# mLSTM cell phase: head-output transposes moved to the PSUM banks of the inter-chunk product, and the per-chunk order on TensorE, ScalarE and VectorE rearranged

A Trainium2 kernel in raw Bass, reviewed for correctness before it was run.

## The reference

~~~python
import math
import jax, jax.numpy as jnp
from jax import lax
import numpy as np
D_MODEL = 1024
BATCH = 1
SEQ = 512
DEPTH = 2
MIX_W = 768
XATT_HEADS = 4
XATT_DH = 64
XATT_W = XATT_HEADS * XATT_DH
MEM_LEN = 256
CONV_K = 3
ML_HEADS = 6
ML_DH = MIX_W // ML_HEADS
CHUNK = 128
D_IN_CONV = 3 * MIX_W + XATT_W
D_IN_MLSTM = 4 * MIX_W + 2 * ML_HEADS + XATT_W
N_CONV = (DEPTH + 1) // 2
N_MLSTM = DEPTH // 2
N_EXPERTS = 32
N_GROUPS = 8
EXPERTS_PER_GROUP = N_EXPERTS // N_GROUPS
TOP_K = 2
D_FF = 512
MOE_BLOCK = 128
ALPHA = (2.0 * DEPTH) ** 0.25
BETA = (8.0 * DEPTH) ** -0.25
LN_EPS = 1e-5
kernel_name = "hybrid_conv_mlstm_xattn_moe_deepnorm"
def layer_norm(x, g, b):
    xf = x.astype(jnp.float32)
    mu = jnp.mean(xf, axis=-1, keepdims=True)
    var = jnp.mean(jnp.square(xf - mu), axis=-1, keepdims=True)
    return ((xf - mu) * lax.rsqrt(var + LN_EPS) * g + b).astype(x.dtype)
def conv_mixer(x, w_in, conv_w):
    proj = x @ w_in
    bg = proj[..., :MIX_W]
    cg = proj[..., MIX_W:2 * MIX_W]
    xin = proj[..., 2 * MIX_W:3 * MIX_W]
    q_mem = proj[..., 3 * MIX_W:]
    u = cg * xin
    seq = u.shape[1]
    up = jnp.pad(u, ((0, 0), (CONV_K - 1, 0), (0, 0)))
    c = (conv_w[0] * up[:, 0:seq] + conv_w[1] * up[:, 1:seq + 1] + conv_w[2] * up[:, 2:seq + 2])
    return bg * c, q_mem
def mlstm_cell(q, k, v, log_i, log_f):
    nb, nh, seq, dh = q.shape
    nc = seq // CHUNK
    q = q.reshape(nb, nh, nc, CHUNK, dh)
    k = k.reshape(nb, nh, nc, CHUNK, dh)
    v = v.reshape(nb, nh, nc, CHUNK, dh)
    log_i = log_i.reshape(nb, nh, nc, CHUNK)
    log_f = log_f.reshape(nb, nh, nc, CHUNK)
    b = jnp.cumsum(log_f, axis=-1)
    g = b[..., -1]
    a = g[..., None] - b + log_i
    def step(carry, inp):
        c_st, n_st, m_st = carry
        kc, vc, ac, gc = inp
        m_new = jnp.maximum(gc + m_st, ac.max(-1))
        decay = jnp.exp(gc + m_st - m_new)
        w = jnp.exp(ac - m_new[..., None])
        c_new = decay[..., None, None] * c_st + jnp.einsum('bhl,bhld,bhle->bhde', w, kc, vc)
        n_new = decay[..., None] * n_st + jnp.einsum('bhl,bhld->bhd', w, kc)
        return (c_new, n_new, m_new), (c_st, n_st, m_st)
    init = (jnp.zeros((nb, nh, dh, dh), jnp.float32),
            jnp.zeros((nb, nh, dh), jnp.float32),
            jnp.zeros((nb, nh), jnp.float32))
    xs = (jnp.moveaxis(k, 2, 0), jnp.moveaxis(v, 2, 0), jnp.moveaxis(a, 2, 0), jnp.moveaxis(g, 2, 0))
    _, (c_prev, n_prev, m_prev) = lax.scan(step, init, xs)
    c_prev = jnp.moveaxis(c_prev, 0, 2)
    n_prev = jnp.moveaxis(n_prev, 0, 2)
    m_prev = jnp.moveaxis(m_prev, 0, 2)
    causal = jnp.tril(jnp.ones((CHUNK, CHUNK), dtype=bool))
    d = jnp.where(causal, b[..., :, None] - b[..., None, :] + log_i[..., None, :], -jnp.inf)
    inter = b + m_prev[..., None]
    m_t = jnp.maximum(d.max(-1), inter)
    s = jnp.einsum('bhcld,bhcsd->bhcls', q, k) * jnp.exp(d - m_t[..., None])
    w_inter = jnp.exp(inter - m_t)
    num = (jnp.einsum('bhcls,bhcsd->bhcld', s, v)
           + w_inter[..., None] * jnp.einsum('bhcld,bhcde->bhcle', q, c_prev))
    den = s.sum(-1) + w_inter * jnp.einsum('bhcld,bhcd->bhcl', q, n_prev)
    h = num / jnp.maximum(jnp.abs(den), jnp.exp(-m_t))[..., None]
    return h.reshape(nb, nh, seq, dh)
def mlstm_mixer(x, w_in, gate_b, norm_g):
    nb, seq, _ = x.shape
    proj = x @ w_in
    o0 = 4 * MIX_W
    def heads(t):
        return t.reshape(nb, seq, ML_HEADS, ML_DH).transpose(0, 2, 1, 3).astype(jnp.float32)
    q = heads(proj[..., 0:MIX_W])
    k = heads(proj[..., MIX_W:2 * MIX_W]) * (ML_DH ** -0.5)
    v = heads(proj[..., 2 * MIX_W:3 * MIX_W])
    o_gate = proj[..., 3 * MIX_W:4 * MIX_W]
    log_i = (proj[..., o0:o0 + ML_HEADS] + gate_b[:ML_HEADS]).astype(jnp.float32).transpose(0, 2, 1)
    log_f = jax.nn.log_sigmoid((proj[..., o0 + ML_HEADS:o0 + 2 * ML_HEADS]
                                + gate_b[ML_HEADS:]).astype(jnp.float32)).transpose(0, 2, 1)
    q_mem = proj[..., o0 + 2 * ML_HEADS:]
    h = mlstm_cell(q, k, v, log_i, log_f)
    mu = jnp.mean(h, axis=-1, keepdims=True)
    var = jnp.mean(jnp.square(h - mu), axis=-1, keepdims=True)
    h = ((h - mu) * lax.rsqrt(var + LN_EPS)).transpose(0, 2, 1, 3).reshape(nb, seq, MIX_W)
    h = (h * norm_g).astype(x.dtype)
    return jax.nn.sigmoid(o_gate) * h, q_mem
def cross_attention(q_mem, mem, w_kv):
    nb, seq, _ = q_mem.shape
    kv = mem @ w_kv
    k = kv[..., :XATT_W].reshape(nb, -1, XATT_HEADS, XATT_DH)
    v = kv[..., XATT_W:].reshape(nb, -1, XATT_HEADS, XATT_DH)
    q = q_mem.reshape(nb, seq, XATT_HEADS, XATT_DH)
    s = jnp.einsum('bshd,bmhd->bhsm', q, k).astype(jnp.float32) * (XATT_DH ** -0.5)
    p = jax.nn.softmax(s, axis=-1).astype(v.dtype)
    return jnp.einsum('bhsm,bmhd->bshd', p, v).reshape(nb, seq, XATT_W)
def grouped_moe(x2, router_w, router_b, w_gate, w_up, w_down):
    n_tok, d = x2.shape
    scores = jax.nn.sigmoid((x2 @ router_w).astype(jnp.float32))
    sel = (scores + router_b).reshape(n_tok, N_GROUPS, EXPERTS_PER_GROUP)
    group_score = lax.top_k(sel, TOP_K)[0].sum(-1)
    _, g_idx = lax.top_k(group_score, 1)
    in_group = jnp.take_along_axis(sel, g_idx[:, :, None], axis=1)[:, 0]
    _, local = lax.top_k(in_group, TOP_K)
    expert = g_idx * EXPERTS_PER_GROUP + local
    gates = jnp.take_along_axis(scores, expert, axis=1)
    gates = gates / gates.sum(-1, keepdims=True)
    n_asg = n_tok * TOP_K
    e_flat = expert.reshape(n_asg)
    tok_flat = jnp.repeat(jnp.arange(n_tok, dtype=jnp.int32), TOP_K)
    g_flat = gates.reshape(n_asg)
    counts = jax.ops.segment_sum(jnp.ones((n_asg,), jnp.int32), e_flat, num_segments=N_EXPERTS)
    padded = (counts + MOE_BLOCK - 1) // MOE_BLOCK * MOE_BLOCK
    pad_end = jnp.cumsum(padded)
    pad_start = pad_end - padded
    start = jnp.cumsum(counts) - counts
    order = jnp.argsort(e_flat)
    e_sorted = e_flat[order]
    dest = pad_start[e_sorted] + (jnp.arange(n_asg, dtype=jnp.int32) - start[e_sorted])
    n_rows = ((n_asg + MOE_BLOCK - 1) // MOE_BLOCK + N_EXPERTS) * MOE_BLOCK
    n_blocks = n_rows // MOE_BLOCK
    tok_buf = jnp.zeros((n_rows,), jnp.int32).at[dest].set(tok_flat[order])
    gate_buf = jnp.zeros((n_rows,), x2.dtype).at[dest].set(g_flat[order].astype(x2.dtype))
    block_start = jnp.arange(n_blocks, dtype=jnp.int32) * MOE_BLOCK
    block_expert = jnp.clip(jnp.searchsorted(pad_end, block_start, side='right'), 0, N_EXPERTS - 1)
    xb = x2[tok_buf].reshape(n_blocks, MOE_BLOCK, d)
    def expert_block(args):
        xblk, e = args
        h = jax.nn.silu(xblk @ w_gate[e]) * (xblk @ w_up[e])
        return h @ w_down[e]
    yb = lax.map(expert_block, (xb, block_expert)).reshape(n_rows, d)
    return jnp.zeros_like(x2).at[tok_buf].add(yb * gate_buf[:, None])
def setup_inputs(seed: int = 0) -> dict:
    key = jax.random.key(seed)
    ks = jax.random.split(key, 20)
    f32 = jnp.float32
    nrm = lambda k, s, sc: jax.random.normal(k, s, f32) * sc
    gate_i = nrm(ks[5], (N_MLSTM, ML_HEADS), 0.1)
    gate_f = jax.random.uniform(ks[6], (N_MLSTM, ML_HEADS), f32, 3.0, 6.0)
    return {
        "x": nrm(ks[0], (BATCH, SEQ, D_MODEL), 1.0),
        "mem": nrm(ks[1], (BATCH, MEM_LEN, D_MODEL), 1.0),
        "conv_w_in": nrm(ks[2], (N_CONV, D_MODEL, D_IN_CONV), D_MODEL ** -0.5),
        "conv_w": nrm(ks[3], (N_CONV, CONV_K, MIX_W), CONV_K ** -0.5),
        "mlstm_w_in": nrm(ks[4], (N_MLSTM, D_MODEL, D_IN_MLSTM), D_MODEL ** -0.5),
        "mlstm_gate_b": jnp.concatenate([gate_i, gate_f], axis=-1),
        "mlstm_norm_g": 1.0 + nrm(ks[7], (N_MLSTM, MIX_W), 0.02),
        "w_kv_mem": nrm(ks[8], (DEPTH, D_MODEL, 2 * XATT_W), D_MODEL ** -0.5),
        "w_out": nrm(ks[9], (DEPTH, MIX_W + XATT_W, D_MODEL), (MIX_W + XATT_W) ** -0.5 * BETA),
        "ln1_g": 1.0 + nrm(ks[10], (DEPTH, D_MODEL), 0.02),
        "ln1_b": nrm(ks[11], (DEPTH, D_MODEL), 0.02),
        "ln2_g": 1.0 + nrm(ks[12], (DEPTH, D_MODEL), 0.02),
        "ln2_b": nrm(ks[13], (DEPTH, D_MODEL), 0.02),
        "router_w": nrm(ks[14], (D_MODEL, N_EXPERTS), D_MODEL ** -0.5),
        "router_b": nrm(ks[15], (N_EXPERTS,), 0.01),
        "w_gate": nrm(ks[16], (DEPTH, N_EXPERTS, D_MODEL, D_FF), D_MODEL ** -0.5),
        "w_up": nrm(ks[17], (DEPTH, N_EXPERTS, D_MODEL, D_FF), D_MODEL ** -0.5),
        "w_down": nrm(ks[18], (DEPTH, N_EXPERTS, D_FF, D_MODEL), D_FF ** -0.5 * BETA),
    }
def reference(x, mem, conv_w_in, conv_w, mlstm_w_in, mlstm_gate_b, mlstm_norm_g, w_kv_mem, w_out,
              ln1_g, ln1_b, ln2_g, ln2_b, router_w, router_b, w_gate, w_up, w_down):
    nb, seq, d = x.shape
    for i in range(DEPTH):
        j = i // 2
        if i % 2 == 0:
            h_loc, q_mem = conv_mixer(x, conv_w_in[j], conv_w[j])
        else:
            h_loc, q_mem = mlstm_mixer(x, mlstm_w_in[j], mlstm_gate_b[j], mlstm_norm_g[j])
        h_mem = cross_attention(q_mem, mem, w_kv_mem[i])
        y = jnp.concatenate([h_loc, h_mem], axis=-1) @ w_out[i]
        x = layer_norm(ALPHA * x + y, ln1_g[i], ln1_b[i])
        m = grouped_moe(x.reshape(nb * seq, d), router_w, router_b,
                        w_gate[i], w_up[i], w_down[i]).reshape(nb, seq, d)
        x = layer_norm(ALPHA * x + m, ln2_g[i], ln2_b[i])
    return x
_drawn_inputs = setup_inputs
def setup_inputs(seed=0):
    import zlib
    import numpy as np
    out = dict(_drawn_inputs(seed))
    spreads = {}
    factors = {'mlstm_norm_g': 3.743}
    for name, (base, spread) in spreads.items():
        noise = np.random.default_rng([zlib.crc32(name.encode()), seed]).standard_normal(out[name].shape)
        drawn = base * np.exp(spread * noise) if base else spread * noise
        out[name] = __import__('jax').numpy.asarray(drawn.astype(out[name].dtype))
    for name, factor in factors.items():
        out[name] = (out[name] * factor).astype(out[name].dtype)
    return out
~~~

## The kernel before

This version passed the check below.

Parts that the change does not touch are left out, as marked.

~~~python
import concourse.bass as bass
from concourse import mybir
from contextlib import ExitStack
F32 = mybir.dt.float32
F32R = mybir.dt.float32r
BF16 = mybir.dt.bfloat16
I32 = mybir.dt.int32
U32 = mybir.dt.uint32
ALU = mybir.AluOpType
ACT = mybir.ActivationFunctionType
AX = mybir.AxisListType
P = 128
D_MODEL = 1024
SEQ = 512
DEPTH = 2
MIX_W = 768
XATT_HEADS = 4
XATT_DH = 64
XATT_W = XATT_HEADS * XATT_DH
MEM_LEN = 256
ML_HEADS = 6
ML_DH = MIX_W // ML_HEADS
CHUNK = 128
N_CHUNKS = SEQ // CHUNK
N_EXPERTS = 32
N_GROUPS = 8
PER_GROUP = N_EXPERTS // N_GROUPS
D_FF = 512
ALPHA = (2.0 * DEPTH) ** 0.25
LN_EPS = 1e-5
TT = SEQ // P
KT = D_MODEL // P
MT = MEM_LEN // P
BLK = 64
RING = 3
W_MAT = 4096
W_EXP = 3 * W_MAT
BIG = 1e30
# ... lines 39 to 54 left out
def build_trunk(nc, x, mem, conv_w_in, conv_w, mlstm_w_in, mlstm_gate_b, mlstm_norm_g, w_kv_mem, w_out,
                ln1_g, ln1_b, ln2_g, ln2_b, router_w, router_b, w_gate, w_up, w_down, out, stop=99):
    ctx = ExitStack()
    with ctx:
        phase_sems = []
        def sb(name, shape, dt=F32, at=ctx):
            return at.enter_context(nc.sbuf_tensor(name, shape, dt))
        def sem(name, at=ctx):
            if at is ctx:
                return ctx.enter_context(nc.semaphore(name))
            handle = nc.alloc_semaphore(name=name)
# ... lines 66 to 101 left out
        bank = [ctx.enter_context(nc.psum_tensor(f"bank{i}", [P, 512], F32)) for i in range(8)]
# ... lines 103 to 105 left out
        x1_dram = [nc.dram_tensor(f"x1_rows_{l}", [2 * SEQ, D_MODEL // 2], F32, kind="Internal").ap()
                   for l in range(DEPTH)]
        y_dram = [nc.dram_tensor(f"expert_rows_{l}", [N_EXPERTS * BLK, D_MODEL], F32, kind="Internal").ap()
# ... lines 109 to 134 left out
        class Attention:
# ... lines 136 to 168 left out
            def dve(self, dve, step, h):
# ... lines 170 to 191 left out
                else:
                    dve.wait_ge(self.valued, h + 1)
                    rows = slice(64 * (h % 2), 64 * (h % 2) + 64)
                    nc.vector.tensor_copy(headsT[rows, 6 + h // 2, :], bank[5][rows, :]).then_inc(self.out, 1)
            def act(self, act, step, h):
                if step != "S":
# ... lines 198 to 231 left out
        def std_of_tile(act, t, var_ready, std_ready):
            act.wait_ge(var_ready, t + 1)
            nc.scalar.activation(mv[:, t, 3:4], mv[:, t, 1:2], ACT.Sqrt, bias=eps_col[:, :]).then_inc(std_ready, 1)
        x2_half = halves_at("x2_half", [P, KT, SEQ], xT_at, ring_at + 4 * 2 * W_EXP)
        def conv_phase():
            ph = ExitStack()
            ph.callback(end_phase)
            with ph:
# ... lines 240 to 270 left out
                UB = 3
# ... lines 272 to 296 left out
                with nc.Block() as block:
# ... lines 298 to 328 left out
                    def _(sp):
# ... lines 330 to 342 left out
                        sp.dma_start(router_bias[:, :], router_b.unsqueeze(0).broadcast_to([P, N_EXPERTS])).then_inc(in_small, 16)
                        sp.dma_start(norm_g_sb[:, :], mlstm_norm_g[0].rearrange("(h p) -> p h", p=P), allow_slow_non_contiguous=True).then_inc(in_small, 16)
                        for j in range(2):
                            sp.dma_start(gate_bias[32 * j:32 * j + ML_HEADS, :],
# ... lines 347 to 446 left out
                    def _(dve):
# ... lines 448 to 452 left out
                        for st in split_script:
# ... lines 454 to 465 left out
                            elif kind in ("xin", "bg"):
# ... lines 467 to 478 left out
                                else:
                                    nc.vector.tensor_tensor(headsT[:, f, :], cb, o[:, :], ALU.mult).then_inc(by_dve, 1)
                                    dve.wait_ge(by_dve, 2 * f + 2)
                            if kind in [z[0] for z in units]:
                                n += 1
        def out_and_route_phase(l):
            ph = ExitStack()
            ph.callback(end_phase)
            with ph:
# ... lines 488 to 508 left out
                POS_BANK, CODE_BANK = (bank[7], bank[0]), bank[1]
# ... lines 510 to 513 left out
                with nc.Block() as block:
# ... lines 515 to 604 left out
                    def _(act):
                        act.wait_ge(in_w_out[l], 16)
                        for k in range(KT):
                            nc.scalar.copy(w_half[0][:, k, :], w_out_sb[:, k, :])
                            nc.scalar.copy(h_half[0][:, k, :], headsT[:, k, :]).then_inc(hi_ready, 1)
                        for kind, t in [("L", 0), ("L", 1), ("T", 0), ("R", 0), ("L", 2), ("T", 1), ("R", 1), ("T", 2),
                                        ("R", 2), ("L", 3), ("T", 3), ("R", 3)]:
                            if kind == "L":
                                std_of_tile(act, t, var_ready, std_ready)
                            elif kind == "T":
                                for b in range(2):
                                    act.wait_ge(turned, 2 * t + b + 1)
                                    nc.scalar.copy(xT[:, 4 * b:4 * b + 4, t * P:(t + 1) * P],
                                                   bank[4 + b][:, :].rearrange("p (k s) -> p k s", k=4)).then_inc(copied, 1)
                            elif kind == "R":
                                act.wait_ge(routed, t + 1)
                                nc.scalar.activation(score[:, t, :], bank[6][:, t * 32:(t + 1) * 32],
                                                     ACT.Sigmoid).then_inc(scored, 1)
                    @block.vector
                    def _(dve):
                        dve_chain.bind(dve)
                        then = dve_chain.then
                        V = nc.vector
# ... lines 628 to 702 left out
                        for k in range(KT):
                            dve.wait_ge(hi_ready, k + 1)
                            V.tensor_tensor(w_half[1][:, k, :], w_out_sb[:, k, :], w_half[0][:, k, :], ALU.subtract)
                            V.tensor_tensor(h_half[1][:, k, :], headsT[:, k, :], h_half[0][:, k, :],
                                            ALU.subtract).then_inc(lo_ready, 1)
                        dve.wait_ge(in_ln, 32)
# ... lines 709 to 724 left out
        def expert_phase(l):
            ph = ExitStack()
            ph.callback(end_phase)
            with ph:
# ... lines 729 to 741 left out
                X_BANK, H_BANK = bank[0], bank[1]
                GU_BANK, Y_BANK = bank[2:5], bank[5:8]
                with nc.Block() as block:
# ... lines 745 to 765 left out
                    def _(pe):
                        def turn_rows(e, j, count):
# ... lines 768 to 770 left out
                            for c in range(4):
                                last = nc.tensor.transpose(X_BANK[:, c * P:(c + 1) * P], xg[j][:, c::4], ident[:, :])
                            last.then_inc(xturned, 1)
                        def gate_up(e, j, count, first=False):
# ... lines 775 to 786 left out
                        def turn_hidden(e, j):
# ... lines 788 to 790 left out
                            for c in range(2):
                                last = nc.tensor.transpose(H_BANK[:, c * P:(c + 1) * P], hid[j][:, c::2], ident[:, :])
                            last.then_inc(hturned, 1)
                        def down(e, j, count, first=False):
# ... lines 795 to 889 left out
        def later_blocks(l, ph):
# ... lines 891 to 939 left out
            def later_pe(pe):
                def step(e, n, b):
# ... lines 942 to 948 left out
                    for t in range(TT):
                        last = nc.tensor.transpose(bank[5][:, t * P:(t + 1) * P],
                                                   gated2[:, t, :, :].rearrange("p h r -> p (h r)"), ident[:, :])
                    last.then_inc(gturned, 1)
                    pe.wait_ge(gathered, 16 * (n + 1))
                    pe.wait_ge(code_read, n + 1)
                    for c in range(4):
                        last = nc.tensor.transpose(bank[1][:, c * P:(c + 1) * P], xg[:, c::4], ident[:, :])
                    last.then_inc(xturned, 1)
                    pe.wait_ge(xcopied, n + 1)
# ... lines 959 to 968 left out
                    for c in range(2):
                        last = nc.tensor.transpose(bank[3][:, c * P:(c + 1) * P], hid[:, c::2], ident[:, :])
                    last.then_inc(hturned, 1)
                    pe.wait_ge(hcopied, n + 1)
# ... lines 973 to 996 left out
            def later_dve(dve):
                dve_chain.bind(dve)
                V = nc.vector
# ... lines 1000 to 1039 left out
        def combine_phase(l):
# ... lines 1041 to 1043 left out
            with ph:
# ... lines 1045 to 1054 left out
                with nc.Block() as block:
# ... lines 1056 to 1114 left out
                    def _(pe):
                        later_pe(pe)
                        if not last_layer:
                            for t in range(TT):
                                pe.wait_ge(normed, t + 1)
                                for b in range(2):
                                    if t:
                                        pe.wait_ge(lo_ready, 2 * t - 1 + b)
                                    for j in range(4):
                                        k = 4 * b + j
                                        last = nc.tensor.transpose(bank[b][:, j * P:(j + 1) * P],
                                                                   x_sb[:, t, k * P:(k + 1) * P], ident[:, :])
                                    last.then_inc(turned, 1)
                    @block.scalar
                    def _(act):
                        def gate_first(t):
                            act.wait_ge(fetched[t], 32)
                            nc.scalar.mul(rows[:, 2 * t, :], rows[:, 2 * t, :], gates[:, t, 0:1]).then_inc(first_gated, 1)
                        def leading(t):
                            for b in range(2):
# ... lines 1135 to 1138 left out
                        for t in range(TT):
# ... lines 1140 to 1142 left out
                            act.wait_ge(inverted, t + 1)
                            nc.scalar.activation(x_sb[:, t, :], x_sb[:, t, :], ACT.Identity, bias=mv[:, t, 3:4],
                                                 scale=mv[:, t, 2:3]).then_inc(normalized, 1)
                            if t and not last_layer:
# ... lines 1147 to 1149 left out
        def mlstm_phase():
            ph = ExitStack()
            ph.callback(end_phase)
            HD = ML_DH + 1
            with ph:
# ... lines 1155 to 1163 left out
                probsT = take(10264, 1024).rearrange("p (m t) -> p m t", m=MT)
                top_row, total_row = R1[0:ML_HEADS, 11288:11800], sb("top_next", [ML_HEADS, 1 + 2 * N_CHUNKS], at=ph)
                ogate = sb("ogate", [P, TT, MIX_W], at=ph)
                qmT = sb("qmT1", [P, 2, SEQ], at=ph)
                row_sel = sb("row_sel", [ML_HEADS, ML_HEADS, P], at=ph)
                cols = sb("cols", [P, N_CHUNKS, P], at=ph)
                vec = (sb("att_top1", [P, 8], at=ph), sb("att_sum1", [P, 4], at=ph), sb("att_inv1", [P, 4], at=ph))
                row = lambda i: headsT[0:ML_HEADS, i, :]
                in_gate, log_f, b_row, t_row, decay_out = row(0), row(1), row(2), row(3), headsT[:, 5, :]
                flat = xT[:, :, :].rearrange("p k s -> p (k s)")
                cell = lambda i, n: flat[:, i * 784:i * 784 + ML_HEADS * n].rearrange("p (h d) -> p h d", h=ML_HEADS)
                ex, S, kw, qC, state = cell(0, P), cell(1, P), cell(2, P), cell(3, HD), cell(4, HD)
                hh = qmT[:, :, :].rearrange("p j s -> p (j s)")[:, 0:ML_HEADS * P].rearrange("p (h d) -> p h d", h=ML_HEADS)
                den = sb("den", [P, ML_HEADS], at=ph)
                stat6, mv6 = sb("stat6", [P, ML_HEADS, 6], at=ph), sb("mv6", [P, ML_HEADS, 2], at=ph)
                std6 = sb("std6", [P, ML_HEADS], at=ph)
                decay = sb("decay", [P, ML_HEADS, N_CHUNKS], at=ph)
                consts, in_w = s("consts"), [s(f"in_slab{i}") for i in range(2)]
                w_hi_ready, w_lo_ready = s("w_hi"), s("w_lo")
# ... lines 1183 to 1205 left out
                for i, (kind, n) in enumerate(pieces):
                    if kind != "wide":
                        results.append((kind, n, 2 + i % 3, kind != "gates"))
                        ends.append((ends[-1] if ends else 0) + 1)
                    elif n % 4 < 3:
                        ends.append(ends[-1] + 1)
                    else:
# ... lines 1213 to 1239 left out
                with nc.Block() as block:
# ... lines 1241 to 1259 left out
                    def _(pe):
# ... lines 1261 to 1305 left out
                        read_out(pe, len(results) - 3)
                        for c in range(N_CHUNKS):
                            nc.tensor.transpose(bank[2][:, c * P:(c + 1) * P], decay_out[:, c * P:(c + 1) * P], ident[:, :])
                        for h in range(ML_HEADS):
                            last = nc.tensor.matmul(bank[3][:, h * N_CHUNKS:(h + 1) * N_CHUNKS], row_sel[:, h, :],
                                                    decay_out[0:ML_HEADS, P - 1::P], start=True, stop=True)
                        last.then_inc(cols_turned, 1)
                    @block.scalar
                    def _(act):
                        act_chain.bind(act)
                        then = act_chain.then
                        def take_out(m):
                            what, n, b, _ = results[m]
                            if what == "gates":
                                act.wait_ge(g_abs, 1)
                                then(nc.scalar.activation(t_row, t_row, ACT.Exp, scale=-1.0))
                                nc.scalar.activation(t_row, t_row, ACT.Ln, bias=1.0).then_inc(g_exp, 1)
                            elif what != "v":
                                o = bank[b]
                                act.wait_ge(projected, ended(m))
                                if what == "qm":
                                    ins = nc.scalar.copy(qmT[:, n, :], o[:, :])
                                elif what == "q":
                                    ins = nc.scalar.copy(qT[:, n, :], o[:, :])
                                elif what == "k":
                                    ins = nc.scalar.mul(kT[:, n, :], o[:, :], ML_DH ** -0.5)
                                elif what == "vo":
                                    nc.scalar.copy(v_aug[:, n, 4:6, 0:ML_DH], o[:, 0:256].rearrange("p (h d) -> p h d", h=2))
                                    ins = nc.scalar.activation(ogate[:, n, 0:256], o[:, 256:512], ACT.Sigmoid)
# ... lines 1335 to 1338 left out
                        for st in split_script:
                            kind = st[0]
                            if kind in ("S", "T", "V"):
                                att.act(act, kind, st[1])
                            elif kind == "W":
                                i = st[1]
                                raw = raw_weights(act, i)
# ... lines 1346 to 1351 left out
                                last.then_inc(w_hi_ready, 1)
                            elif kind != "wide" or st[1] % 4 == 3:
                                for _ in range(TT if kind == "wide" else 1):
                                    take_out(m)
                                    m += 1
                        act.wait_ge(m_ready, 1)
                        for c in range(N_CHUNKS):
                            z = slice(c * P, (c + 1) * P)
                            nc.scalar.activation(decay_out[0:ML_HEADS, z], top_row[:, z], ACT.Exp,
                                                 bias=total_row[:, c:c + 1], scale=-1.0)
                            nc.scalar.activation(decay_out[96:96 + ML_HEADS, z], in_gate[:, z], ACT.Exp,
                                                 bias=total_row[:, N_CHUNKS + 1 + c:N_CHUNKS + 2 + c])
                        nc.scalar.activation(decay_out[64:64 + ML_HEADS, :], b_row, ACT.Exp, scale=-1.0).then_inc(rows_ready, 1)
                    @block.vector
                    def _(dve):
                        dve_chain.bind(dve)
                        then = dve_chain.then
                        V = nc.vector
                        m = 0
                        dve.wait_ge(consts, 1)
                        for st in split_script:
                            kind = st[0]
                            if kind in ("S", "T", "V"):
                                att.dve(dve, kind, st[1])
                            elif kind == "W":
                                i = st[1]
                                raw, (hi, lo) = raw_weights(dve, i), w_half[i % 4]
# ... lines 1379 to 1381 left out
                                last.then_inc(w_lo_ready, 1)
                            elif kind == "gates":
                                o = bank[results[m][2]]
                                m += 1
# ... lines 1386 to 1394 left out
                                then(V.memset(total_row[:, 0:1], 0.0))
                                for c in range(N_CHUNKS):
                                    z = slice(c * P, (c + 1) * P)
                                    then(V.tensor_tensor_scan(b_row[:, z], t_row[:, z], log_f[:, z], 0.0, ALU.mult, ALU.add))
                                then(V.tensor_tensor(in_gate, in_gate, b_row, ALU.subtract))
                                for c in range(N_CHUNKS):
                                    z = slice(c * P, (c + 1) * P)
                                    at_last = slice((c + 1) * P - 1, (c + 1) * P)
                                    then(V.tensor_tensor_scan(top_row[:, z], in_gate[:, z], in_gate[:, z],
                                                              total_row[:, c:c + 1], ALU.max, ALU.max))
                                    if c < N_CHUNKS - 1:
                                        then(V.tensor_tensor(total_row[:, c + 1:c + 2], top_row[:, at_last], b_row[:, at_last],
                                                             ALU.add))
                                    then(V.tensor_scalar(total_row[:, N_CHUNKS + 1 + c:N_CHUNKS + 2 + c], top_row[:, at_last],
                                                         -1.0, None, ALU.mult))
                                then(V.tensor_copy(decay_out[32:32 + ML_HEADS, :], in_gate))
                                V.tensor_tensor(b_row, b_row, top_row, ALU.add).then_inc(m_ready, 1)
                            elif kind != "wide":
                                m += 1
                            elif st[1] == 3:
                                for t in range(TT):
                                    dve.wait_ge(projected, ended(m))
                                    V.tensor_copy(v_aug[:, t, 0:4, 0:ML_DH],
                                                  bank[results[m][2]][:, :].rearrange("p (h d) -> p h d", h=4)).then_inc(by_dve, 1)
                                    m += 1
                        dve.wait_ge(cols_turned, 1)
                        then(V.tensor_copy(cols[:, :, :].rearrange("p c x -> p (c x)"), bank[2][:, :]))
                        then(V.tensor_copy(decay[:, :, :].rearrange("p h c -> p (h c)"), bank[3][:, 0:ML_HEADS * N_CHUNKS]))
                cell_phase(ph, locals_of=dict(qT=qT, kT=kT, v_aug=v_aug, ogate=ogate, row_sel=row_sel, cols=cols, top_row=top_row,
                                              ex=ex, S=S, kw=kw, qC=qC, state=state, den=den, stat6=stat6, mv6=mv6, std6=std6,
                                              decay=decay, hh=hh))
        def cell_phase(ph, locals_of):
            d = locals_of
            qT, kT, v_aug, ogate, row_sel, cols, top_row = (d[n] for n in ("qT", "kT", "v_aug", "ogate", "row_sel", "cols", "top_row"))
            ex, S, kw, qC, state, den = (d[n] for n in ("ex", "S", "kw", "qC", "state", "den"))
            stat6, mv6, std6, decay, hh = (d[n] for n in ("stat6", "mv6", "std6", "decay", "hh"))
            HD = ML_DH + 1
            s = lambda n: sem("p5_" + n, ph)
            spread, compared, exped, weighed = s("spread"), s("compared"), s("exped"), s("weighed")
            k_turned, k_weighed, inter, intra, added = s("k_turned"), s("k_weighed"), s("inter"), s("intra"), s("added")
            updated, state_ready, var6, std_done = s("updated"), s("state_ready"), s("var6"), s("std_done")
            h_ready, h_turned, h_out, inter_read = s("h_ready"), s("h_turned"), s("h_out"), s("inter_read")
            scored = s("scored")
            pair = lambda b, w: [bank[b + i][:, 0:3 * w].rearrange("p (h d) -> p h d", h=3) for i in range(2)]
            W_COL, C_COL, EM_COL, WS_COL = 0, 32, 64, 96
            with nc.Block() as block:
                @block.sync
                def _(sp):
                    sp.dma_start(w_out_sb, w_out[1].rearrange("(k p) n -> p k n", p=P)).then_inc(in_w_out[1], 16)
                @block.tensor
                def _(pe):
                    def front(c):
                        z = slice(c * P, (c + 1) * P)
                        if c > 1:
                            pe.wait_ge(h_out, 2 * (c - 1))
                        elif c:
                            pe.wait_ge(k_weighed, c)
                        for h in range(ML_HEADS):
                            last = nc.tensor.matmul(pair(0, P)[h // 3][:, h % 3, :], row_sel[:, h, :], top_row[:, z],
                                                    start=True, stop=True)
                        last.then_inc(spread, 1)
                        if c:
                            pe.wait_ge(state_ready, c)
                        for h in range(ML_HEADS):
                            last = nc.tensor.matmul(pair(2, P)[h // 3][:, h % 3, :], kT[:, h, z], qT[:, h, z], start=True, stop=True)
                        last.then_inc(scored, 1)
                        if c < N_CHUNKS - 1:
                            pe.wait_ge(compared, c + 1)
                            for h in range(ML_HEADS):
                                last = nc.tensor.transpose(pair(0, P)[h // 3][:, h % 3, :], kT[:, h, z], ident[:, :])
                            last.then_inc(k_turned, 1)
                    def turn_out(c):
                        pe.wait_ge(h_ready, c + 1)
                        if c + 1 < N_CHUNKS - 1:
                            pe.wait_ge(k_weighed, c + 2)
                        else:
                            pe.wait_ge(compared, N_CHUNKS)
                        for h in range(ML_HEADS):
                            last = nc.tensor.transpose(pair(0, P)[h // 3][:, h % 3, :], hh[:, h, :], ident[:, :])
                        last.then_inc(h_turned, 1)
                    front(0)
                    for c in range(N_CHUNKS):
                        z = slice(c * P, (c + 1) * P)
                        if c:
                            if c > 1:
                                pe.wait_ge(inter_read, c - 1)
                            pe.wait_ge(state_ready, c)
                            for h in range(ML_HEADS):
                                last = nc.tensor.matmul(pair(6, HD)[h // 3][:, h % 3, :], qT[:, h, z], state[:, h, :],
                                                        start=True, stop=True)
                            last.then_inc(inter, 1)
                        pe.wait_ge(weighed, c + 1)
                        if c:
                            pe.wait_ge(added, c)
                        for h in range(ML_HEADS):
                            last = nc.tensor.matmul(pair(4, HD)[h // 3][:, h % 3, :], S[:, h, :], v_aug[:, c, h, :],
                                                    start=True, stop=True)
                        last.then_inc(intra, 1)
                        if c < N_CHUNKS - 1:
                            pe.wait_ge(k_weighed, c + 1)
                            for h in range(ML_HEADS):
                                last = nc.tensor.matmul(pair(2, HD)[h // 3][:, h % 3, :], kw[:, h, :], v_aug[:, c, h, :],
                                                        start=True, stop=True)
                            last.then_inc(updated, 1)
                        if c:
                            turn_out(c - 1)
                        if c < N_CHUNKS - 1:
                            front(c + 1)
                    turn_out(N_CHUNKS - 1)
                @block.scalar
                def _(act):
                    def write_out(c):
                        act.wait_ge(h_turned, c + 1)
                        for i in range(2):
                            for j in range(3):
                                h = 3 * i + j
                                last = nc.scalar.mul(headsT[:, h, c * P:(c + 1) * P], pair(0, P)[i][:, j, :], norm_g_sb[:, h:h + 1])
                            last.then_inc(h_out, 1)
                    for c in range(N_CHUNKS):
                        act.wait_ge(compared, c + 1)
                        nc.scalar.activation(ex[:, :, :], ex[:, :, :], ACT.Exp, scale=-1.0).then_inc(exped, 1)
                        if c:
                            act.wait_ge(var6, c)
                            nc.scalar.activation(std6[:, :], mv6[:, :, 1], ACT.Sqrt, bias=eps_col[:, :]).then_inc(std_done, 1)
                            write_out(c - 1)
                    act.wait_ge(var6, N_CHUNKS)
                    nc.scalar.activation(std6[:, :], mv6[:, :, 1], ACT.Sqrt, bias=eps_col[:, :]).then_inc(std_done, 1)
                    write_out(N_CHUNKS - 1)
                @block.vector
                def _(dve):
                    dve_chain.bind(dve)
                    then = dve_chain.then
                    V = nc.vector
                    three = lambda a, i: a[:, 3 * i:3 * i + 3, :]
                    col = lambda c, kind, i, w: cols[:, c, kind + 3 * i:kind + 3 * i + 3].unsqueeze(2).broadcast_to([P, 3, w])
                    def compare(c):
                        dve.wait_ge(spread, c + 1)
                        if c:
                            dve.wait_ge(weighed, c)
                        for h in range(ML_HEADS):
                            last = V.scalar_tensor_tensor(ex[:, h, :], pair(0, P)[h // 3][:, h % 3, :],
                                                          cols[:, c, C_COL + h:C_COL + h + 1], future_big[:, :],
                                                          ALU.subtract, ALU.max)
                        last.then_inc(compared, 1)
                    def weigh_keys(c):
                        dve.wait_ge(k_turned, c + 1)
                        if c:
                            dve.wait_ge(updated, c)
                        for i in range(2):
                            last = V.tensor_tensor(three(kw, i), pair(0, P)[i], col(c, WS_COL, i, P), ALU.mult)
                        last.then_inc(k_weighed, 1)
                    def weigh_scores(c):
                        dve.wait_ge(exped, c + 1)
                        dve.wait_ge(scored, c + 1)
                        if c:
                            dve.wait_ge(intra, c)
                        for i in range(2):
                            last = V.tensor_tensor(three(S, i), pair(2, P)[i], three(ex, i), ALU.mult)
                        last.then_inc(weighed, 1)
                    def sums_and_state(c):
                        if c:
                            dve.wait_ge(inter, c)
                            for i in range(2):
                                last = V.tensor_tensor(three(qC, i), pair(6, HD)[i], col(c, W_COL, i, HD), ALU.mult)
                            last.then_inc(inter_read, 1)
                            dve.wait_ge(inter_read, c)
                        dve.wait_ge(intra, c + 1)
                        for i in range(2):
                            if c:
                                last = V.tensor_tensor(three(qC, i), pair(4, HD)[i], three(qC, i), ALU.add)
                            else:
                                last = V.tensor_copy(three(qC, i), pair(4, HD)[i])
                        last.then_inc(added, 1)
                        dve.wait_ge(added, c + 1)
                        if c < N_CHUNKS - 1:
                            dve.wait_ge(updated, c + 1)
                            for h in range(ML_HEADS):
                                new = pair(2, HD)[h // 3][:, h % 3, :]
                                if c:
                                    last = V.scalar_tensor_tensor(state[:, h, :], state[:, h, :], decay[:, h, c:c + 1], new,
                                                                  ALU.mult, ALU.add)
                                else:
                                    last = V.tensor_copy(state[:, h, :], new)
                            last.then_inc(state_ready, 1)
                    def divide(c):
                        dcol = qC[:, :, ML_DH]
                        then(V.scalar_tensor_tensor(den[:, :], dcol, -1.0, dcol, ALU.mult, ALU.max))
                        then(V.tensor_tensor(den[:, :], den[:, :], cols[:, c, EM_COL:EM_COL + ML_HEADS], ALU.max))
                        then(V.reciprocal(den[:, :], den[:, :]))
                        if c:
                            dve.wait_ge(h_turned, c)
                        then(V.tensor_tensor(hh[:, :, :], qC[:, :, 0:ML_DH], den[:, :].unsqueeze(2).broadcast_to([P, ML_HEADS, ML_DH]),
                                             ALU.mult))
                        for h in range(ML_HEADS):
                            last = V.bn_stats(stat6[:, h, :], hh[:, h, :])
                        then(last)
                        for h in range(ML_HEADS):
                            last = V.bn_aggr(mv6[:, h, :], stat6[:, h, :])
                        last.then_inc(var6, 1)
                    def norm(c):
                        dve.wait_ge(std_done, c + 1)
                        then(V.reciprocal(std6[:, :], std6[:, :]))
                        for h in range(ML_HEADS):
                            last = V.tensor_scalar(hh[:, h, :], hh[:, h, :], mv6[:, h, 0:1], std6[:, h:h + 1], ALU.subtract, ALU.mult)
                        then(last)
                        V.tensor_tensor(hh[:, :, :], hh[:, :, :], ogate[:, c, :].rearrange("p (h d) -> p h d", h=ML_HEADS),
                                        ALU.mult).then_inc(h_ready, 1)
                    compare(0)
                    weigh_keys(0)
                    weigh_scores(0)
                    for c in range(N_CHUNKS):
                        sums_and_state(c)
                        if c < N_CHUNKS - 1:
                            if c:
                                norm(c - 1)
                            compare(c + 1)
                        elif c:
                            norm(c - 1)
                        divide(c)
                        if c < N_CHUNKS - 2:
                            weigh_keys(c + 1)
                        if c < N_CHUNKS - 1:
                            weigh_scores(c + 1)
                    norm(N_CHUNKS - 1)
        def dump():
            done = sem("dumped")
            with nc.Block() as block:
                @block.sync
                def _(sp):
                    sp.dma_start(out[0].rearrange("(t p) d -> p t d", t=TT), x_sb[:, :, :]).then_inc(done, 16)
                    sp.wait_ge(done, 16)
        conv_phase()
        out_and_route_phase(0)
        if stop == 1:
            return dump()
        expert_phase(0)
        combine_phase(0)
        if stop == 3:
            return dump()
        mlstm_phase()
        out_and_route_phase(1)
        if stop == 5:
            return dump()
        expert_phase(1)
        combine_phase(1)
_INS = ['x', 'mem', 'conv_w_in', 'conv_w', 'mlstm_w_in', 'mlstm_gate_b', 'mlstm_norm_g', 'w_kv_mem', 'w_out',
        'ln1_g', 'ln1_b', 'ln2_g', 'ln2_b', 'router_w', 'router_b', 'w_gate', 'w_up', 'w_down']
def kernel(**inputs):
    import numpy as _np
    import concourse.bacc as _bacc
    from concourse.bass_utils import run_bass_kernel_spmd as _run
    nc = _bacc.Bacc("TRN2", target_bir_lowering=False, num_devices=1)
    arrays, args = {}, []
    for name in _INS:
        a = _np.ascontiguousarray(inputs[name])
        arrays[f"in_{name}"] = a
        args.append(nc.dram_tensor(f"in_{name}", a.shape, mybir.dt.from_np(a.dtype), kind="ExternalInput").ap())
    out = nc.dram_tensor("out", (1, SEQ, D_MODEL), F32, kind="ExternalOutput").ap()
    build_trunk(nc, *args, out)
    r = _run(nc, [arrays], core_ids=[0])
    return r.results[0]["out"]
~~~

## The change

The transposed head outputs no longer share banks 0 and 1 with the gate spread and the key transposes. They go to banks 6 and 7, which hold the inter-chunk product only briefly. That frees `front(c + 1)` to run ahead of `turn_out(c - 1)`. ScalarE can then exponentiate the next chunk's weights early, and VectorE can weigh the next chunk's keys and scores before it divides the current chunk, so TensorE waits less on the normalisation chain.

~~~diff
--- before.py
+++ after.py
@@ -1444,11 +1444,9 @@
                 @block.tensor
                 def _(pe):
                     def front(c):
                         z = slice(c * P, (c + 1) * P)
-                        if c > 1:
-                            pe.wait_ge(h_out, 2 * (c - 1))
-                        elif c:
+                        if c:
                             pe.wait_ge(k_weighed, c)
                         for h in range(ML_HEADS):
                             last = nc.tensor.matmul(pair(0, P)[h // 3][:, h % 3, :], row_sel[:, h, :], top_row[:, z],
                                                     start=True, stop=True)
@@ -1464,21 +1462,21 @@
                                 last = nc.tensor.transpose(pair(0, P)[h // 3][:, h % 3, :], kT[:, h, z], ident[:, :])
                             last.then_inc(k_turned, 1)
                     def turn_out(c):
                         pe.wait_ge(h_ready, c + 1)
-                        if c + 1 < N_CHUNKS - 1:
-                            pe.wait_ge(k_weighed, c + 2)
+                        if c < N_CHUNKS - 1:
+                            pe.wait_ge(inter_read, c + 1)
                         else:
-                            pe.wait_ge(compared, N_CHUNKS)
+                            pe.wait_ge(h_out, 2 * c)
                         for h in range(ML_HEADS):
-                            last = nc.tensor.transpose(pair(0, P)[h // 3][:, h % 3, :], hh[:, h, :], ident[:, :])
+                            last = nc.tensor.transpose(pair(6, P)[h // 3][:, h % 3, :], hh[:, h, :], ident[:, :])
                         last.then_inc(h_turned, 1)
                     front(0)
                     for c in range(N_CHUNKS):
                         z = slice(c * P, (c + 1) * P)
                         if c:
                             if c > 1:
-                                pe.wait_ge(inter_read, c - 1)
+                                pe.wait_ge(h_out, 2 * (c - 1))
                             pe.wait_ge(state_ready, c)
                             for h in range(ML_HEADS):
                                 last = nc.tensor.matmul(pair(6, HD)[h // 3][:, h % 3, :], qT[:, h, z], state[:, h, :],
                                                         start=True, stop=True)
@@ -1495,31 +1493,33 @@
                             for h in range(ML_HEADS):
                                 last = nc.tensor.matmul(pair(2, HD)[h // 3][:, h % 3, :], kw[:, h, :], v_aug[:, c, h, :],
                                                         start=True, stop=True)
                             last.then_inc(updated, 1)
+                        if c < N_CHUNKS - 1:
+                            front(c + 1)
                         if c:
                             turn_out(c - 1)
-                        if c < N_CHUNKS - 1:
-                            front(c + 1)
                     turn_out(N_CHUNKS - 1)
                 @block.scalar
                 def _(act):
                     def write_out(c):
                         act.wait_ge(h_turned, c + 1)
                         for i in range(2):
                             for j in range(3):
                                 h = 3 * i + j
-                                last = nc.scalar.mul(headsT[:, h, c * P:(c + 1) * P], pair(0, P)[i][:, j, :], norm_g_sb[:, h:h + 1])
+                                last = nc.scalar.mul(headsT[:, h, c * P:(c + 1) * P], pair(6, P)[i][:, j, :], norm_g_sb[:, h:h + 1])
                             last.then_inc(h_out, 1)
-                    for c in range(N_CHUNKS):
+                    def weights(c):
                         act.wait_ge(compared, c + 1)
                         nc.scalar.activation(ex[:, :, :], ex[:, :, :], ACT.Exp, scale=-1.0).then_inc(exped, 1)
+                    weights(0)
+                    for c in range(N_CHUNKS):
+                        if c < N_CHUNKS - 1:
+                            weights(c + 1)
                         if c:
-                            act.wait_ge(var6, c)
-                            nc.scalar.activation(std6[:, :], mv6[:, :, 1], ACT.Sqrt, bias=eps_col[:, :]).then_inc(std_done, 1)
                             write_out(c - 1)
-                    act.wait_ge(var6, N_CHUNKS)
-                    nc.scalar.activation(std6[:, :], mv6[:, :, 1], ACT.Sqrt, bias=eps_col[:, :]).then_inc(std_done, 1)
+                        act.wait_ge(var6, c + 1)
+                        nc.scalar.activation(std6[:, :], mv6[:, :, 1], ACT.Sqrt, bias=eps_col[:, :]).then_inc(std_done, 1)
                     write_out(N_CHUNKS - 1)
                 @block.vector
                 def _(dve):
                     dve_chain.bind(dve)
@@ -1604,18 +1604,16 @@
                     weigh_scores(0)
                     for c in range(N_CHUNKS):
                         sums_and_state(c)
                         if c < N_CHUNKS - 1:
-                            if c:
-                                norm(c - 1)
                             compare(c + 1)
-                        elif c:
+                        if c:
                             norm(c - 1)
-                        divide(c)
                         if c < N_CHUNKS - 2:
                             weigh_keys(c + 1)
                         if c < N_CHUNKS - 1:
                             weigh_scores(c + 1)
+                        divide(c)
                     norm(N_CHUNKS - 1)
         def dump():
             done = sem("dumped")
             with nc.Block() as block:
~~~

## The check

The check is the build for the chip, then a run in the instruction-level simulator with its race detector on. The run must end, and the outputs must be finite and agree with the reference within bounds. The ways it can end:

A. it passes
B. a data race: two accesses to the same memory (SBUF, PSUM or DRAM) that nothing orders, a PSUM bank conflict among them
C. a semaphore race: a wait that different increments can meet, or an increment or clear that is not ordered with a wait and can change what the wait sees
D. deadlock or hang: instructions wait on each other for ever, whether the build finds the cycle, the simulator stops, or the run times out
E. NaN or inf turns up in an output or on the way
F. wrong values: finite, but they differ from the reference by more than the check allows
G. a read of memory that was never written or still holds another tile's data, or an access out of bounds
H. the build refuses the kernel: no space, an operand or instruction that the hardware rules do not allow, or a check of the builder such as low-precision accumulation
I. the chip stops the program with an error

## The review, before the run

`N_CHUNKS` is 4, so every trip can be counted.

**Banks 6 and 7 (least trusted).** They have two PE writers, `inter` and `turn_out`, and two readers: DVE in `sums_and_state` and ACT in `write_out`.
- `turn_out(c-1)` runs in trip c after inter(c). It waits `inter_read >= c` through `pe.wait_ge(inter_read, c + 1)`. DVE increments `inter_read` once in each of trips 1, 2 and 3, after its second read of the pair. The waits for 1, 2 and 3 therefore name exactly the right read.
- inter(c) for c = 2 and 3 waits `h_out >= 2` and `h_out >= 4`. `write_out` increments twice per chunk, so these mean `write_out(0)` and `write_out(1)` are complete.
- `turn_out(3)` waits `h_out >= 6`, which is `write_out(2)`.
- DVE reads inter(c+1) only after that matmul, which itself follows `h_out`. ACT and DVE therefore never read one bank together, which the Trainium skill's PSUM page lists as a collision.
- Columns: 3·129 = 387 for inter and 3·128 = 384 for the transposes. Both fit 512, and each reader reads only columns just written.

**Banks 0 and 1.** ACT no longer touches them. Spread(c) waits `k_weighed >= c`, so `weigh_keys(c-1)` has read the old transposes. `weigh_keys` runs for chunks 0, 1 and 2, giving 3 increments, and `front(3)` needs 3. Key transposes follow `compared >= c+1`.

**Banks 2 to 5.** Scores(c) wait `state_ready >= c`. The update waits `weighed >= c+1` earlier in its trip. Intra waits `added >= c`. All are unchanged and still correct with `front` moved earlier.

**Deadlock trace.**
- Trip 0: DVE gives `compared` 2, `k_weighed` 2, `weighed` 2, then `var6` 1. ACT does `weights(1)`, then `std_done` 1.
- Trip 1: PE gives inter 1, intra 2, updated 2, spread 3. `sums_and_state(1)` and `compare(2)` release the rest of `front(2)` and ACT's `weights(2)`. `norm(0)` has `std_done` 1 and gives `h_ready` 1. `turn_out(0)` gives `h_turned` 1, which `divide(1)` needs.
- Trip 2: PE needs `h_out` 2. ACT reaches `write_out(0)` right after `weights(2)`, whose `compared >= 3` was met before `norm(0)`. `norm(1)` needs `std_done` 2, which follows `var6` 2 from `divide(1)`. `weights(3)` needs `compared` 4, given before `norm(1)`.
- Trip 3: `h_out` 4 comes from `write_out(1)`. `norm(2)`, `turn_out(2)`, `divide(3)`, `write_out(2)`, `std_done` 4, `norm(3)`, `turn_out(3)` and `write_out(3)` follow in that order. No cycle exists.

**DVE buffers under the new order.**
- `qC`: `sums_and_state` waits for its own `added`. `divide(c)` is now directly followed by `sums_and_state(c+1)`, but every `qC` read in `divide` is wrapped in `then`. The key and score weighing placed between do not touch `qC`.
- `hh`: `norm(c-1)` still precedes `divide(c)`, and `dve.wait_ge(h_turned, c)` covers both the PE read and the last DVE write.
- `stat6`, `mv6`, `std6`: `norm(c-1)` waits `std_done >= c` before `divide(c)` rewrites the statistics. ACT writes the next `std6` only after `divide(c)` gives `var6 >= c+1`, by which time `norm(c-1)` is past its `then(last)`.
- `ex`: `compare(c+1)` waits `weighed >= c+1`. The weighing waits `exped`, and `weights(c+1)` waits `compared >= c+2`, so running it ahead overwrites nothing live.
- `kw`, `S` and `state` are held by `updated`, `intra` and `inter` as before.

**Semaphores.** Each has one incrementing engine, and no wait exceeds its total. All totals are as before: `h_out` 8, `inter_read` 3, `h_turned` 4. The final `h_out` is left to the block's end, as in the passing version.

**Values.** Chunk indices for `ogate`, `cols` and `headsT` are unchanged, and the arithmetic is identical. The transposes keep their shape and dtype.

A 97%-level argument exists for the visible code. The remainder is the omitted helpers (`then`, `end_phase`), which the change does not alter.

Chances: A 94, B 2, C 1, D 1, E 0.3, F 0.7, G 0.5, H 0.4, I 0.1.

Forecast: A

## The result

The version passed the check.

## Which parts matter

Each of these was run through the same check:

- the change without its part at lines 1468 to 1473 (from `if c + 1 < N_CHUNKS - 1:`) of the kernel before: failed with a data race ("PsumBankConflict: PSUM bank conflict (core 0): PE WRITE(bank0) and the earlier DVE READ(bank0) both use PSUM bank 0, partitions 0-31, and nothing orders them: the earlier instruction is DVE instruction #537 and engine PE is only synchronized with DVE instructions through #536. Two engines may not access one 2048-byte PSUM bank within the same 32-partition quadrant at the same time, reads included and whether or not their bytes overlap (here partitions 0-127 on DVE and 0-127 on PE): the bank is one single-ported RAM per partition and the hardware does not")
- the change without its part at lines 1480 to 1480 (from `pe.wait_ge(inter_read, c - 1)`) of the kernel before: failed with a data race ("PsumBankConflict: PSUM bank conflict (core 0): Activation READ(bank6) and the earlier PE WRITE(bank6) both use PSUM bank 6, partitions 0-31, and nothing orders them: the earlier instruction is PE instruction #2783 and engine Activation is only synchronized with PE instructions through #2780. Two engines may not access one 2048-byte PSUM bank within the same 32-partition quadrant at the same time, reads included and whether or not their bytes overlap (here partitions 0-127 on PE and 0-127 on Activation): the bank is one single-ported RAM per partition and")
- the change without its part at lines 1511 to 1521 (from `last = nc.scalar.mul(headsT[:, h, c * P:(c + 1) * P], pair(0, P)[i][:,`) of the kernel before: failed with a data race ("PsumBankConflict: PSUM bank conflict (core 0): Activation READ(bank0) and the earlier DVE READ(bank0) both use PSUM bank 0, partitions 0-31, and nothing orders them: the earlier instruction is DVE instruction #537 and engine Activation is only synchronized with DVE instructions through #536. Two engines may not access one 2048-byte PSUM bank within the same 32-partition quadrant at the same time, reads included and whether or not their bytes overlap (here partitions 0-127 on DVE and 0-127 on Activation): the bank is one single-ported RAM per partition an")

## Why

The change moves the transposes of `hh` from banks 0 and 1 to banks 6 and 7 and lets `front(c + 1)` run before `turn_out(c - 1)`. Each run with a part left out failed on a bank that the missing part had covered.

**Banks 6 and 7, handing back to the inter product.** In trip c, PE writes inter(c), then DVE reads it, then `turn_out(c-1)` writes the same banks, then ACT reads them in `write_out(c-1)`. Before inter(c) may write again, ACT must be finished with chunk c-2. That is `pe.wait_ge(h_out, 2 * (c - 1))`: 2 for c = 2 and 4 for c = 3, with two increments per `write_out`. The old `pe.wait_ge(inter_read, c - 1)` is useless here, because `turn_out(c-2)` already waited for that value. The run that kept the old line failed with "Activation READ(bank6) and the earlier PE WRITE(bank6)".

**Banks 6 and 7, handing over to the transposes.** `turn_out(c)` waits `pe.wait_ge(inter_read, c + 1)` for c = 0, 1 and 2, and DVE gives 1, 2 and 3 after reading both banks. `h_ready` already carries this order. `norm(c)` follows `sums_and_state(c + 1)` on DVE, and the latter waits on its own `inter_read`. By reading, the explicit wait restates that order (not run). `turn_out(3)` waits `h_out >= 6`, which is `write_out(2)`.

**Banks 0 and 1.** They now hold only spreads and key transposes, read only by DVE. `pe.wait_ge(k_weighed, c)` protects the next spread.

With the old `turn_out` kept, PE's `turn_out(0)` turned `hh` into bank 0 after `front(2)`. Its wait `k_weighed >= 2` covers chunk 1's keys, but by then the banks hold chunk 2's. In the new DVE order, `weigh_keys(2)` comes after the `norm(0)` that releases `turn_out(0)`. The run failed with "PE WRITE(bank0) and the earlier DVE READ(bank0)".

With ACT's part left out, `write_out` still read bank 0. That run failed with "Activation READ(bank0) and the earlier DVE READ(bank0)", a conflict of two reads.

**Order of the queues.** The old wait in `front` would have been a trap. In PE's order `front(2)` now comes first and `turn_out(0)` second. Kept as it was, `front(2)` would wait for `h_out >= 2`, which ACT gives only after the `h_turned` of `turn_out(0)`. PE would wait on its own later instruction (not run). In the version as changed, `front(2)` needs `k_weighed` 2, `state_ready` 2 and `compared` 3, none of which needs `turn_out(0)`.

**SBUF buffers.** `hh` is rewritten in `divide(c)` after `dve.wait_ge(h_turned, c)`. `mv6` and `std6` are safe because `norm(c-1)`, with its wait `std_done >= c` and its `then(last)`, still precedes `divide(c)`, and ACT writes the next `std6` only after `var6 >= c+1`. `ex` is safe because `compare(c+1)` waits `weighed >= c + 1` before overwriting it.

**Not settled.** The left-out `turn_out` part undid its banks and its waits together. The left-out ACT part undid its banks and its loop order together. The new wait in `front`, PE's order and DVE's order were not tried alone. The messages name no loop trip; the `turn_out(0)` named above for bank 0 comes from reading the code.

## On a chip

The pass shows that the simulator's race detector found no unordered PSUM bank access, and the Trainium skill's PSUM page says the chip raises an error for bank collisions, reads against reads included. Whether the new order saves time is not shown by anything above. Agreement with the reference on a chip would need its own run.

## The review in hindsight

The forecast was right. The deciding step was the bank 6 and 7 ledger: inter(c) for c = 2 and 3 "waits `h_out >= 2` and `h_out >= 4`. `write_out` increments twice per chunk". One of the failed runs shows that this wait is needed.

The trip-by-trip deadlock trace also holds, and it is what clears moving `front(c + 1)` ahead of `turn_out(c - 1)`. It did not say that the old wait in `front` would have hung in the new order.

It named the `inter_read` wait as what orders DVE's read before `turn_out`. It did not notice that `h_ready` already implies this, since `norm(c)` comes after `sums_and_state(c + 1)` on DVE.

One passage is unclear: it says `divide(c)` is "directly followed by `sums_and_state(c+1)`" and then speaks of weighing "placed between". In the new order the weighing comes before `divide(c)`. The conclusion about `qC` is unaffected. The "97%-level argument" also disagrees with the 94 given to A.

## What to carry to other kernels

When a tile moves to another PSUM bank, list the writers and readers of both the old and the new bank, and rebuild every wait from that list; a wait kept from the old tenant can already be satisfied and order nothing. Move the writer and every reader together: a reader left behind reads the wrong bank, and two engines that only read the same bank and quadrant with nothing to order them still conflict. When the order within an engine's queue also changes, recheck what each kept wait covers at its new place in the queue.
